# A change to a kernel

A Trainium2 kernel in raw Bass. Each change is traced through the code before it is run; then its result is given, and at the end why.

## The inputs

From the reference program:

~~~python
D_MODEL = 1024
BATCH = 1
SEQ = 512
DEPTH = 2
N_A_LAYERS = DEPTH // 2
N_B_LAYERS = DEPTH - N_A_LAYERS
HEAD_DIM = 64
ROPE_DIMS = HEAD_DIM // 4
ROPE_THETA = 500000.0
NORM_EPS = 1e-5
Q_BLOCK = 128
DIFF_HEADS = 6
DIFF_V_DIM = 2 * HEAD_DIM
DIFF_QK_WIDTH = DIFF_HEADS * 2 * HEAD_DIM
DIFF_V_WIDTH = DIFF_HEADS * DIFF_V_DIM
MEM_TOKENS = 256
MEM_HEADS = 4
MEM_Q_WIDTH = MEM_HEADS * HEAD_DIM
DIL_GROUPS = ((128, 1), (512, 4), (2048, 16))
DIL_HEADS = 12
DIL_BLOCK = 128
DIL_QK_WIDTH = len(DIL_GROUPS) * DIL_HEADS * HEAD_DIM
A_IN_WIDTH = 2 * DIFF_QK_WIDTH + DIFF_V_WIDTH + MEM_Q_WIDTH
B_IN_WIDTH = DIL_QK_WIDTH + MEM_Q_WIDTH
MIX_OUT_WIDTH = DIFF_V_WIDTH + MEM_Q_WIDTH
PEER_HEADS = 8
PEER_N_KEYS = 128
PEER_N_EXPERTS = PEER_N_KEYS ** 2
PEER_TOPK = 16
PEER_QUERY_DIM = 256
PEER_HALF = PEER_QUERY_DIM // 2
PEER_CHUNK = 128
kernel_name = "hybrid_diffattn_dilated_peer_yoco"
_drawn_inputs = setup_inputs
def setup_inputs(seed: int = 0) -> dict:
    key = jax.random.key(seed)
    ks = jax.random.split(key, 18)
    f32 = jnp.float32
    def nrm(k, shape, scale):
        return jax.random.normal(k, shape, f32) * scale
    def gain(k, shape):
        return 1.0 + 0.02 * jax.random.normal(k, shape, f32)
    D = D_MODEL
    return {
        "x": nrm(ks[0], (BATCH, SEQ, D), 1.0),
        "mem": nrm(ks[1], (BATCH, MEM_TOKENS, D), 1.0),
        "norm_mix": gain(ks[2], (DEPTH, D)),
        "a_w_in": nrm(ks[3], (N_A_LAYERS, D, A_IN_WIDTH), D ** -0.5),
        "a_lambda": nrm(ks[4], (N_A_LAYERS, 4, HEAD_DIM), 0.1),
        "a_subln": gain(ks[5], (N_A_LAYERS, DIFF_V_DIM)),
        "b_w_in": nrm(ks[6], (N_B_LAYERS, D, B_IN_WIDTH), D ** -0.5),
        "norm_mem": gain(ks[7], (DEPTH, D)),
        "w_mem_kv": nrm(ks[8], (DEPTH, D, 2 * MEM_Q_WIDTH), D ** -0.5),
        "w_out": nrm(ks[9], (DEPTH, MIX_OUT_WIDTH, D), MIX_OUT_WIDTH ** -0.5),
        "norm_ffn": gain(ks[10], (DEPTH, D)),
        "peer_wq": nrm(ks[11], (DEPTH, D, PEER_HEADS * PEER_QUERY_DIM), D ** -0.5),
        "peer_keys": nrm(ks[12], (DEPTH, PEER_HEADS, 2, PEER_N_KEYS, PEER_HALF), PEER_HALF ** -0.5),
        "peer_u": nrm(ks[13], (DEPTH, PEER_N_EXPERTS, D), D ** -0.5),
        "peer_v": nrm(ks[14], (DEPTH, PEER_N_EXPERTS, D), PEER_TOPK ** -0.5),
        "shared_norm": gain(ks[15], (D,)),
        "shared_w_kv": nrm(ks[16], (D, 2 * DIL_QK_WIDTH), D ** -0.5),
        "final_norm": gain(ks[17], (D,)),
    }
def setup_inputs(seed=0):
    import zlib
    import numpy as np
    out = dict(_drawn_inputs(seed))
    spreads = {}
    factors = {'a_lambda': 3.219,
     'norm_mem': 7.605,
     'shared_norm': 7.251,
     'final_norm': 8.28,
     'a_subln': 2.968,
     'norm_ffn': 2.975}
    for name, (base, spread) in spreads.items():
        noise = np.random.default_rng([zlib.crc32(name.encode()), seed]).standard_normal(out[name].shape)
        drawn = base * np.exp(spread * noise) if base else spread * noise
        out[name] = jnp.asarray(drawn.astype(out[name].dtype))
    for name, factor in factors.items():
        out[name] = (out[name] * factor).astype(out[name].dtype)
    return out
~~~

## The kernel

This version passes the check below. Parts that the changes do not touch are left out, as marked.

~~~python
import itertools
import math
from contextlib import ExitStack
import numpy as np
import concourse.bass as bass
from concourse import mybir
F32 = mybir.dt.float32
F32R = mybir.dt.float32r
BF16 = mybir.dt.bfloat16
F16 = mybir.dt.float16
U32 = mybir.dt.uint32
ALU = mybir.AluOpType
# ... lines 13 to 15 left out
P = 128
D = 1024
S = 512
M = 256
HD = 64
KC = D // P
TT = S // P
MT = M // P
# ... lines 24 to 26 left out
DIFF_HEADS = 6
# ... lines 28 to 39 left out
LOWEST = -3.4e38
# ... lines 41 to 45 left out
NR = 4
NH = 3
READY = 2
AHEAD = 2
SVK = 2
SVW = 384
SVP = 5
ROWS = [0, 1, 2, 3, 4, 6, 7, 5]
G_MIX0, G_MIX1, G_MEM0, G_MEM1, G_FFN0, G_FFN1, G_SHARED = range(7)
class Steps:
    def __init__(self, eng, sem):
        self.eng, self.sem, self.n, self.turn = eng, sem, 0, 0
# ... lines 58 to 68 left out
    def sb(self, name, shape, dt=F32, side=None):
        return self.ctx.enter_context(self.nc.sbuf_tensor(f"{self.name}_{name}", shape, dt, side=side))
    def ps(self, name, shape, dt=F32):
        return self.ctx.enter_context(self.nc.psum_tensor(f"{self.name}_{name}", shape, dt))
    def sem(self, name):
        self.sems.append(self.nc.alloc_semaphore(f"{self.name}_{name}"))
        return self.sems[-1]
# ... lines 76 to 83 left out
    at = p % SVP * SVK * SVW
# ... lines 85 to 89 left out
    tiles = TT
# ... lines 91 to 95 left out
        bank = st.ps("bank", [P, 4, 512])
        w_loaded = [st.sem(f"w_loaded{u}") for u in range(SVP)]
        next_loaded = [st.sem(f"next_loaded{n}") for n in range(AHEAD)]
        hi_ready, lo_ready, summed, moved, spread = [
            st.sem(s) for s in ("hi_ready", "lo_ready", "summed", "moved", "spread")]
# ... lines 101 to 104 left out
            def _(sp):
                for p in range(SVP, n_chunks * NS):
                    sp.wait_ge(lo_ready, (p - SVP + 1) * SVK)
                    sp.dma_start(shared_piece(raw, p), shared_source(w_dram, p)).then_inc(w_loaded[p % SVP], 16)
                sp.wait_ge(lo_ready, n_chunks * KC)
                for n in range(AHEAD):
                    sp.dma_start(raw[:, AHEAD + n, :].rearrange("p (k f) -> p k f", k=KC), next_w[n])\
                        .then_inc(next_loaded[n], 16)
                for n in range(AHEAD):
                    sp.wait_ge(next_loaded[n], 16)
# ... lines 115 to 148 left out
            def _(dve):
                def lower(c, k):
                    dve.wait_ge(hi_ready, c * KC + k + 1)
                    dve.scalar_tensor_tensor(out=w_lo[:, c % 2, k, :], in0=w_at(c, k), scalar=gain(k),
                                             in1=w_hi[:, c % 2, k, :].bitcast(F32), op0=ALU.mult,
                                             op1=ALU.subtract).then_inc(lo_ready, 1)
                for k in range(KC):
                    lower(0, k)
                for c in range(n_chunks):
                    for t in range(tiles):
                        if c + 1 < n_chunks:
                            lower(c + 1, 2 * t)
                            lower(c + 1, 2 * t + 1)
                        n = c * tiles + t
                        dve.wait_ge(summed, n + 1)
                        dve.tensor_copy(out(t, c), bank[:, n % 4, 0:cw]).then_inc(moved, 1)
def dilated_stage(nc, name, ident, ident_b, masks, h, w_dram, gain, rope, v, mem, mem_dram, o, mix_dram, raw, next_w, merge, split):
    HALF = 2 * P
    LEAD = MT
# ... lines 168 to 173 left out
    UNITS = DIL_END + EARLY
# ... lines 175 to 179 left out
    both, near, peak, below, share, total = merge
# ... lines 181 to 190 left out
    with Stage(nc, name) as st:
# ... lines 192 to 202 left out
        bank = st.ps("bank", [P, 2, 512])
        s_ps = st.ps("s_ps", [P, 2, 2, HALF])
        t_ps = st.ps("t_ps", [P, 2, 512])
        oT_ps = st.ps("oT_ps", [P, 4, P])
        o_ps = st.ps("o_ps", [P, 4, P])
        w_loaded = [st.sem(f"w_loaded{u}") for u in range(2)]
        next_loaded = [st.sem(f"next_loaded{n}") for n in range(AHEAD)]
        next_hi, next_lo = st.sem("next_hi"), st.sem("next_lo")
# ... lines 211 to 213 left out
            st.sem(s) for s in ("hi_ready", "lo_ready", "summed", "bank_free", "shuffled", "sin_ready", "rot_done",
                                "scored", "maxed", "biased", "exped", "turned", "t_moved", "valued", "copied",
                                "returned", "inverted", "o_moved", "near_stored", "near_loaded", "shifted", "cexped", "combined", "own",
                                "mem_k_loaded", "mem_v_loaded")]
# ... lines 218 to 225 left out
        with nc.Block() as block:
            @block.sync
            def _(sp):
                def load(m):
                    sp.dma_start(w[:, m % 2, :, :], w_dram[m]).then_inc(w_loaded[m % 2], 16)
# ... lines 231 to 257 left out
            def _(pool):
                pool.wait_ge(summed, TILES)
                for n in range(AHEAD):
                    pool.wait_ge(next_loaded[n], 16)
                    pool.tensor_copy(split[0][:, n, :], raw[:, n, :]).then_inc(next_hi, 1)
                    pool.wait_ge(next_hi, n + 1)
                    pool.tensor_tensor(split[1][:, n, :], raw[:, n, :], split[0][:, n, :].bitcast(F32),
                                       ALU.subtract).then_inc(next_lo, 1)
                pool.wait_ge(next_lo, AHEAD)
# ... lines 267 to 340 left out
                def turn(n):
                    pe.wait_ge(exped, n + 1)
                    if n:
                        pe.wait_ge(t_moved, n)
                    for hh in range(2):
                        for b in range(4):
                            mm = pe.transpose(t_ps[:, hh, b * P:(b + 1) * P],
                                              e[:, n % 2, hh, b // 2, (b % 2) * P:(b % 2 + 1) * P], ident[:, :])
                    mm.then_inc(turned, 1)
# ... lines 350 to 365 left out
            def _(act):
# ... lines 367 to 385 left out
                def exps(n):
# ... lines 387 to 389 left out
                    for hh in range(2):
                        for a in range(2):
                            fr = e[:, n % 2, hh, a, :] if is_dil(n) else score_banks(n)[:, hh, a, :]
                            ins = act.activation(e[:, n % 2, hh, a, :], fr, ACT.Exp,
# ... lines 394 to 416 left out
            def _(dve):
                step = Steps(dve, own)
                def lower(K):
                    m, k = K // KC, K % KC
                    dve.wait_ge(hi_ready, K + 1)
                    dve.scalar_tensor_tensor(out=w_lo[:, m % 2, k, :], in0=w[:, m % 2, k, :], scalar=gain(m, k),
                                             in1=w_hi[:, m % 2, k, :].bitcast(F32), op0=ALU.mult,
                                             op1=ALU.subtract).then_inc(lo_ready, 1)
# ... lines 425 to 436 left out
                def rotate(m):
                    dve.wait_ge(sin_ready, m - LEAD + 1)
                    dve.wait_ge(bank_free, m + 1)
                    i, slot = (m - LEAD) // 6, (m - LEAD) % 6
# ... lines 441 to 446 left out
                def maximum(n):
# ... lines 448 to 452 left out
                    if is_dil(n):
                        dve.wait_ge(turned, n - 1)
                        for hh in range(2):
                            for a in range(2):
                                ins = dve.tensor_tensor_reduce(
# ... lines 458 to 519 left out
                for s in range(UNITS + 4):
# ... lines 521 to 526 left out
                    for K in range(first_step(s), first_step(s + 1)):
                        rope_turn(K)
                        if K + KC < KSTEPS:
                            lower(K + KC)
# ... lines 531 to 533 left out
                    if s >= 9 and (s - 9) % UP == 0 and (s - 9) // UP < PAIRS - 1:
                        shift((s - 9) // UP)
                    if s >= 10 and (s - 10) % UP == 0 and (s - 10) // UP < PAIRS - 1:
# ... lines 537 to 546 stand in the diff
        layer, kind, half = 1 - q // 4, q // 2 % 2, q % 2
# ... lines 548 to 555 stand in the diff
        ssq = st.sb("ssq", [P, MT + TT])
# ... lines 557 to 563 stand in the diff
        bank = st.ps("bank", [P, 4, 512])
        mem_loaded = [st.sem(f"mem_loaded{t}") for t in range(MT)]
        x_loaded = [st.sem(f"x_loaded{t}") for t in range(TT)]
        next_loaded = [st.sem(f"next_loaded{n}") for n in range(AHEAD)]
# ... lines 568 to 586 stand in the diff
                    sp.dma_start(memx[:, t, :], a["mem"][0][t * P:(t + 1) * P, :]).then_inc(mem_loaded[t], 16)
                sp.dma_start(ident[:, :], a["c_ident"]).then_inc(ident_loaded, 16)
                sp.dma_start(gains[:, :, :], a["gains"]).then_inc(gains_loaded, 16)
                for q in range(RP):
# ... lines 591 to 675 stand in the diff
                        act.wait_ge(mem_squared, MT)
                    else:
# ... lines 678 to 703 stand in the diff
                    dve.wait_ge(summed, n + 1)
                    dve.tensor_copy(to, bank[:, n % 4, 0:M]).then_inc(taken, 1)
                dve.memset(warm[:, 1:2], 0.0).then_inc(zeroed, 1)
                dve.wait_ge(mem_loaded[0], 16)
                dve.tensor_tensor_reduce(junk[:, 0, :], memx[:, 0, :], memx[:, 0, :], 1.0, 0.0, ALU.mult, ALU.add,
                                         ssq[:, 0:1]).then_inc(mem_squared, 1)
                dve.wait_ge(mem_squared, MT)
                dve.tensor_scalar(ssq[:, 0:MT], ssq[:, 0:MT], 1.0 / D, EPS, ALU.mult, ALU.add).then_inc(mem_meaned, 1)
                dve.wait_ge(mem_rooted, 1)
                dve.reciprocal(mrstd[:, :], ssq[:, 0:MT]).then_inc(inverted, 1)
                dve.wait_ge(inverted, 1)
                dve.wait_ge(ident_loaded, 16)
# ... lines 716 to 731 stand in the diff
                        dve.wait_ge(x_squared, 2)
                    dve.tensor_tensor_reduce(junk[:, 0, :], x[:, t, :], x[:, t, :], 1.0, 0.0, ALU.mult, ALU.add,
                                             ssq[:, MT + t:MT + t + 1]).then_inc(x_squared, 1)
# ... lines 735 to 755 stand in the diff
                    dve.tensor_copy(to, fr)
                for n in range(2):
                    dve.tensor_tensor_reduce(junk[:, 0, 0:HD], lam_rows[:, 2 * n * HD:(2 * n + 1) * HD],
                                             lam_rows[:, (2 * n + 1) * HD:(2 * n + 2) * HD], 1.0, 0.0,
                                             ALU.mult, ALU.add, dots[:, n:n + 1]).then_inc(dotted, 1)
                    dve.wait_ge(dotted, n + 1)
                dve.wait_ge(lam_exped, 1)
                step(dve.tensor_tensor(neg_lam, dots[:, 1:2], dots[:, 0:1], ALU.subtract))
# ... lines 764 to 770 stand in the diff
    CW = NA * P // 2
    HALF = 2 * P
    LEAD = MT
    QMEM = 2 * NA
    ITEMS = [("mem", 0), ("mem", 1), ("q", 0), ("k", 0), ("v", 0, 0), ("q", 1), ("v", 0, 1), ("k", 1), ("v", 0, 2),
             ("v", 0, 3), ("q", 2), ("k", 2), ("q", 3), ("v", 1, 0), ("k", 3), ("v", 1, 1), ("q", 4), ("k", 4),
             ("v", 1, 2), ("v", 1, 3), ("q", 5), ("k", 5)]
    KSTEPS = len(ITEMS) * KC
    TILE_ITEMS = [i for i, item in enumerate(ITEMS) if item[0] != "v"]
# ... lines 780 to 786 stand in the diff
    UNITS = [("mem", 0), ("mem", 1)] + [("diff", hd, t) for hd in range(NA - 1) for t in range(TT)]
    UNITS += [("mem", 2), ("diff", NA - 1, 0), ("mem", 3)] + [("diff", NA - 1, t) for t in range(1, TT)]
    NUNITS = len(UNITS)
    last_unit = {hd: max(n for n, u in enumerate(UNITS) if u[:2] == ("diff", hd)) for hd in range(NA)}
# ... lines 791 to 808 left out
    with Stage(nc, name) as st:
# ... lines 810 to 822 left out
        bank = st.ps("bank", [P, 2, 512])
        s_ps = st.ps("s_ps", [P, 2, 512])
        t_ps = st.ps("t_ps", [P, 2, 512])
        o_ps = st.ps("o_ps", [P, 2, 512])
        w_loaded = [st.sem(f"w_loaded{u}") for u in range(2)]
        next_loaded = [st.sem(f"next_loaded{n}") for n in range(AHEAD)]
        next_hi, next_lo = st.sem("next_hi"), st.sem("next_lo")
# ... lines 830 to 845 left out
        def score_banks(n):
            return bank if n >= LAST and (n - LAST) % 2 else s_ps
        def diff_scores(n):
            return score_banks(n)[:, :, 0:blocks(n) * P]
        with nc.Block() as block:
# ... lines 851 to 857 stand in the diff
                    load(q)
                    if q == 5:
                        sp.wait_ge(lo_ready, first_piece["v0"] + 4)
                        sp.dma_start(wv[:, :, :], w_tok[1]).then_inc(v_loaded, 16)
                for n in range(AHEAD):
                    sp.dma_start(raw[:, n, :], next_w[n]).then_inc(next_loaded[n], 16)
                for n in range(AHEAD):
                    sp.wait_ge(next_loaded[n], 16)
            @block.gpsimd
            def _(pool):
                for p in PREPS:
                    for s in range(pieces_of(p)):
                        pool.wait_ge(hi_ready, first_piece[p] + s + 1)
                        if p in ("v0", "v1"):
                            pool.tensor_tensor(v_piece(wv_lo, s), v_piece(wv, s), v_piece(wv_hi, s).bitcast(F32),
                                               ALU.subtract).then_inc(lo_ready, 1)
# ... lines 874 to 877 left out
                for n in range(AHEAD):
                    pool.wait_ge(next_loaded[n], 16)
                    pool.tensor_copy(split[0][:, n, :], raw[:, n, :]).then_inc(next_hi, 1)
                    pool.wait_ge(next_hi, n + 1)
                    pool.tensor_tensor(split[1][:, n, :], raw[:, n, :], split[0][:, n, :].bitcast(F32),
                                       ALU.subtract).then_inc(next_lo, 1)
                pool.wait_ge(next_lo, AHEAD)
            @block.tensor
            def _(pe):
                def product(K):
# ... lines 888 to 891 left out
                    if what[0] == "v":
                        c, t = what[1:]
                        if t == 0 and k % 2 == 0:
                            pe.wait_ge(lo_ready, first_piece[f"v{c}"] + k // 2 + 1)
                        at = slice(t * P, (t + 1) * P)
                        for s, (a, b) in enumerate(((h_hi, wv_hi), (h_hi, wv_lo), (h_lo, wv_hi))):
                            mm = pe.matmul(bank[:, i % 2, 0:CW], a[:, k, at], b[:, k, :],
# ... lines 899 to 905 stand in the diff
                                           start=(k == 0 and s == 0), stop=(k == KC - 1 and s == 2))
                    if k == KC - 1:
                        mm.then_inc(summed, 1)
                def scores(n):
# ... lines 910 to 914 left out
                    if is_diff(n):
                        _, hd, t = UNITS[n]
# ... lines 917 to 937 left out
                def turn(n):
# ... lines 939 to 951 left out
                def output(n):
# ... lines 953 to 955 left out
                    if is_diff(n):
                        _, hd, t = UNITS[n]
# ... lines 958 to 974 left out
                for s in range(NUNITS + 3):
# ... lines 976 to 984 left out
                    if 0 <= s - 2 < NUNITS:
                        turn(s - 2)
            @block.scalar
            def _(act):
                def prepare(p):
                    if p in ("v0", "v1"):
                        act.wait_ge(v_loaded, 16 * (1 + (p == "v1")))
                        if p == "v1":
                            act.wait_ge(summed, item_of[("v", 0, TT - 1)] + 1)
# ... lines 994 to 1002 stand in the diff
                    act.wait_ge(biased, n + 1)
                    if n >= 3:
                        act.wait_ge(turned, n - 2)
                    if is_diff(n):
                        width = blocks(n) * P
                        for p in range(2):
                            ins = act.activation(e[:, n % 3, p, 0:width], score_banks(n)[:, p, 0:width], ACT.Exp,
                                                 bias=stat[:, n, 1, p:p + 1], scale=SCALE,
                                                 accum_out=stat[:, n, 2, p:p + 1])
                    else:
                        for hh in range(2):
                            for a in range(2):
                                at, z = slice(a * HALF, (a + 1) * HALF), 2 * a + hh
                                ins = act.activation(e[:, n % 3, hh, at], score_banks(n)[:, hh, at], ACT.Exp,
                                                     bias=stat[:, n, 1, z:z + 1], scale=SCALE,
                                                     accum_out=stat[:, n, 2, z:z + 1])
                    ins.then_inc(exped, 1)
                def move_turned(n):
                    act.wait_ge(turned, n + 1)
# ... lines 1022 to 1024 left out
                    act.activation(eT[:, n % 2, 0:width], t_ps[:, :, :].rearrange("p a b -> p (a b)")[:, 0:width],
                                   ACT.Copy).then_inc(t_moved, 1)
                def root(i):
# ... lines 1028 to 1035 stand in the diff
                for s in range(NUNITS + 4):
                    if 0 <= s - 3 < NUNITS:
                        move_turned(s - 3)
                    if 0 <= s - 1 < NUNITS:
                        exps(s - 1)
                    if s < LAST:
                        for K in range(first_step(s), first_step(s + 1)):
                            if K % KC == 0:
                                for p in PREP_AT.get(K // KC, ()):
# ... lines 1045 to 1051 left out
            def _(dve):
# ... lines 1053 to 1078 left out
                def finish(n):
                    dve.wait_ge(valued, n + 1)
                    dve.wait_ge(inverted, n + 1)
                    if is_diff(n):
                        _, hd, t = UNITS[n]
# ... lines 1084 to 1178 left out
def out_stage(nc, name, ident, w_dram, q_dram, o, strided, o_gain, x_gain, x, rstd, h, ring, split, ss, merge, mix_dram, warm):
    HALF = D // 2
    BANKS = 4
    STRIDED_TO = DIL_HEADS * HD // P
    HEAD = DIFF_HEADS - 1
# ... lines 1184 to 1186 left out
    raw, hi, lo = ring
# ... lines 1188 to 1194 left out
        diag = st.sb("diag", [P, TT, P])
        t_ps = st.ps("t_ps", [P, BANKS, 512])
        bank = st.ps("bank", [P, 2, 2, 512])
# ... lines 1198 to 1212 left out
        def wait_w_lo(eng, k):
            if k < AHEAD:
                return
            if by_pool(k):
                eng.wait_ge(w_lo_pool, (k - AHEAD) // 2 + 1)
            else:
                eng.wait_ge(w_lo_dve, (k - AHEAD) // 2 + 1)
# ... lines 1220 to 1250 left out
            def _(pool):
                for k in range(AHEAD, KC):
                    if by_pool(k):
                        pool.wait_ge(w_hi_ready, k - AHEAD + 1)
                        pool.tensor_tensor(w_lo(k), raw[:, k % NR, :], w_hi(k).bitcast(F32),
                                           ALU.subtract).then_inc(w_lo_pool, 1)
# ... lines 1257 to 1273 left out
                def turn_x(t):
                    pe.wait_ge(diag_ready, t + 1)
                    for f in range(KC):
                        if t and f % 2 == 0:
                            pe.wait_ge(x_lo_ready, (t - 1) * BANKS + f // 2 + 1)
                        mm = pe.matmul(x_bank(f), x[:, t, f * P:(f + 1) * P], diag[:, t, :], start=True, stop=True)
                        if f % 2:
                            mm.then_inc(x_turned, 1)
# ... lines 1282 to 1303 left out
                def upper_w(k):
                    act.wait_ge(loaded[k % NR], 16 * loads(k))
                    act.activation(w_hi(k), raw[:, k % NR, :], ACT.Copy).then_inc(w_hi_ready, 1)
# ... lines 1307 to 1391 left out
                def lower_w(k):
                    dve.wait_ge(w_hi_ready, k - AHEAD + 1)
                    dve.tensor_tensor(w_lo(k), raw[:, k % NR, :], w_hi(k).bitcast(F32),
                                      ALU.subtract).then_inc(w_lo_dve, 1)
# ... lines 1396 to 1452 left out
NQ = 2 * HEADS
# ... lines 1454 to 1457 left out
TD = TT - 1
SD = TD * P
NTD = SD // TB
def peer_stage(nc, name, ident, iota16, iota2, h, ring, src, x, rstd, rows_of, drams, warm, final=None, next_w=None):
# ... lines 1462 to 1464 left out
    PIECES = 2
# ... lines 1466 to 1475 left out
    wq, keys, u_dram, v_dram = src
    u_rows, v_rows, gain_row = rows_of
    g_dram, h_dram, x_dram = drams
    x_hi, x_lo = h
    raw, hi, lo = ring
# ... lines 1481 to 1522 left out
    with Stage(nc, name) as st:
# ... lines 1524 to 1565 left out
            t_ps = early.ps("t_ps", [P, 512])
# ... lines 1567 to 1575 left out
        diag = st.sb("diag", [P, TT, P])
        bank = st.ps("bank", [P, TD, 2, 512])
        turn_ps = st.ps("turn_ps", [P, 2, 512])
        next_loaded = [st.sem(f"next_loaded{p}") for p in range(SVP if next_w is not None else 0)]
# ... lines 1580 to 1621 left out
        with nc.Block() as block:
            @block.sync
            def _(sp):
                def load(n):
                    wait_lo(sp, n - NR)
                    sp.dma_start(raw[:, n % NR, :], block_source(n)).then_inc(loaded[n % NR], 16)
# ... lines 1628 to 1688 left out
                def lower(m):
                    pool.wait_ge(hi_ready, m + 1 - READY)
                    pool.tensor_tensor(lo[:, m % NH, :], raw[:, m % NR, :], hi[:, m % NH, :].bitcast(F32),
                                       ALU.subtract).then_inc(lo_pool, 1)
# ... lines 1693 to 1785 left out
                def turn_x(t):
                    pe.wait_ge(diag_ready, t + 1)
                    if t == 0:
                        pe.wait_ge(taken, FRONT)
                    for f in range(KC):
                        if t and f % 4 == 0:
                            pe.wait_ge(x_lo_ready, 2 * (t - 1) + f // 4 + 1)
                        mm = pe.matmul(turn_ps[:, f // 4, (f % 4) * P:(f % 4 + 1) * P], x[:, t, f * P:(f + 1) * P],
                                       diag[:, t, :], start=True, stop=True)
                        if f % 4 == 3:
                            mm.then_inc(x_turned, 1)
# ... lines 1797 to 1863 left out
                def upper_w(c):
                    if c >= 2:
                        act.wait_ge(summed, FRONT + CH * (c - 1))
                    for s in range(2):
                        act.wait_ge(weighted, 2 * c + s + 1)
                        act.activation(half_of(w_hi, c, s), half_of(w_raw, c, s), ACT.Copy).then_inc(w_hi_ready, 1)
# ... lines 1870 to 1912 left out
            def _(dve):
# ... lines 1914 to 2049 left out
                def lower(m):
                    dve.wait_ge(hi_ready, m + 1 - READY)
                    dve.tensor_tensor(lo[:, m % NH, :], raw[:, m % NR, :], hi[:, m % NH, :].bitcast(F32),
                                      ALU.subtract).then_inc(lo_dve, 1)
# ... lines 2054 to 2083 left out
                def lower_w(c, s):
                    dve.wait_ge(w_hi_ready, 2 * c + s + 1)
                    dve.tensor_tensor(half_of(w_lo, c, s), half_of(w_raw, c, s), half_of(w_hi, c, s).bitcast(F32),
                                      ALU.subtract).then_inc(w_lo_ready, 1)
# ... lines 2088 to 2164 left out
def trunk(nc, a, out):
    with ExitStack() as ctx:
        def sb(name, shape, dt=F32):
            return ctx.enter_context(nc.sbuf_tensor(name, shape, dt))
# ... lines 2169 to 2177 left out
        gains = sb("gains", [P, 7, KC])
        subln = sb("subln", [P, 2])
        rstd = sb("rstd", [P, TT])
        neg_lam = sb("neg_lam", [P, 1])
        warm = sb("warm", [P, 16])
        raw = sb("raw", [P, NR, D])
# ... lines 2184 to 2188 left out
        mem_dram = nc.dram_tensor("mem_kv", (P, 2, MT, M), F32).ap()
        def peer_ring(st, side=None):
            return raw, st.sb("hi", [P, NH, D], F32R, side), st.sb("lo", [P, NH, D], F32R, side)
        def mix_out(layer, o, strided, o_gain, ring, split, ss=None, merge=None):
            out_stage(nc, f"o{layer}", ident, a[f"w_out{layer}"], a[f"w_peer_q{layer}"], o, strided, o_gain,
                      lambda f: gains[:, G_FFN0 + layer, f:f + 1], x, rstd, h, ring, split, ss, merge, mix_dram, warm)
        def peer(layer, ring, final=None, next_w=None):
            src = (a[f"w_peer_q{layer}"], a[f"keys{layer}"], a[f"u{layer}"], a[f"v{layer}"])
            peer_stage(nc, f"p{layer}", ident, iota_row[:, 0:TOPK], iota2, h, ring, src, x, rstd,
                       (a[f"u_rows{layer}"], a[f"v_rows{layer}"], a[f"ffn{layer}"].broadcast_to([P, D])), (g_dram, h_dram, x_dram),
                       warm[:, 4 + 6 * layer:10 + 6 * layer], final, next_w)
# ... lines 2200 to 2205 stand in the diff
                lam_rows = st2.sb("lam_rows", [P, 4 * HD])
                front_stage(nc, a, (ident, [
                    (iota_row[:, :], a["c_iota"]), (cos[:, :], a["c_cos"]), (sin[:, :], a["c_sin"]),
                    (subln[:, 0:1], a["subln"]), (wide[:, :], a["c_causal"]), (wide_masks[:, :, :], a["c_masks"]),
                    (lam_rows[:, :], a["lam"].broadcast_to([P, 4 * HD])),
                ], [
# ... lines 2212 to 2220 stand in the diff
            peer_st = Stage(nc, "peer0")
            ring = peer_ring(peer_st, "right")
            mix_out(0, o, False, lambda f: subln[:, 1:2] if f < DIFF_HEADS else None, ring, split, ss)
        peer(0, ring, next_w=a["w_shared_v"])
        peer_st.ctx.close()
        with Stage(nc, "layer1") as st:
            mem = (st.sb("mem_kT", [P, MT, M], side="right"), st.sb("mem_v", [P, MT, M], side="right"))
# ... lines 2228 to 2232 left out
            with Stage(nc, "dil") as st2:
# ... lines 2234 to 2236 left out
                split = [st.sb("w" + n, [P, AHEAD, D], F32R, side="right")[:, :, :] for n in ("_hi", "_lo")]
# ... lines 2238 to 2286 left out
        at = [(g * DIL_HEADS + 2 * i) * HD for g in range(3)]
# ... lines 2288 to 2321 left out
~~~

## The check

Each version is built for the chip and then run in the instruction-level simulator with its race detector on. The run must end, and the outputs must be finite and agree with the reference within bounds. A version can fail by a data race, a semaphore race, a deadlock, NaN or inf, wrong values, a read of memory that it has not written, or a refusal by the build. The simulator fills memory that was never written with NaN and refuses most reads of bytes that still belong to an earlier tile.

## Change 1, to the kernel above

~~~diff
--- before.py
+++ after.py
@@ -537,10 +537,13 @@
                         combine((s - 10) // UP)
                 dve.wait_ge(combined, PAIRS - 1)
                 dve.wait_ge(o_moved, UNITS)
-def front_stage(nc, a, consts, x, gains, rstd, h, mem0, mem_dram, raw, next_w, warm):
+def front_stage(nc, a, consts, x, gains, rstd, h, mem0, mem_dram, raw, next_w, split, warm):
     PIECE = KC * P
     PIECES = 8
     RP = NR
+    RW = 6
+    AHEAD_F = 3
+    EARLY_F = KC // 2
     x_hi, x_lo = h
     ident, loads, narrowed, lam_rows, neg_lam = consts
     def piece_source(q):
@@ -548,8 +551,8 @@
         if kind == 0:
             return a[f"w_mem_k{layer}"][half]
         return a[f"w_mem_v{layer}"][0][:, half * (KC // 2):(half + 1) * (KC // 2), :]
-    def flat(t):
-        return t.rearrange("p a b -> p (a b)")
+    def by_vector(q):
+        return q == 1
     with Stage(nc, "front") as st:
         memx = st.sb("memx", [P, MT, D])
         junk = st.sb("junk", [P, 2, D])
@@ -557,7 +560,7 @@
         mrstd = st.sb("mrstd", [P, MT])
         diag = st.sb("diag", [P, MT + TT, P])
         mem = [[st.sb(f"mem{layer}_{n}", [P, KC, M], F32R) for n in range(2)] for layer in range(2)]
-        w = [st.sb(f"w{n}", [P, PIECES, PIECE], F32R) for n in range(2)]
+        w = [st.sb(f"w{n}", [P, RW, PIECE], F32R) for n in range(2)]
         mem1 = st.sb("mem1", [P, 2, MT, M])
         dots = st.sb("dots", [P, 2])
         t_ps = st.ps("t_ps", [P, 4, 512])
@@ -568,19 +571,29 @@
         raw_loaded = [st.sem(f"raw_loaded{q}") for q in range(RP)]
         ident_loaded, gains_loaded = st.sem("ident_loaded"), st.sem("gains_loaded")
         loaded = [st.sem(f"loaded{n}") for n in range(len(loads))]
-        (mem_squared, x_squared, mem_meaned, x_meaned, mem_rooted, x_rooted, inverted, diag_ready, turned, hi_ready,
-         moved, w_hi_ready, w_lo_ready, summed, taken, stored, dotted, lam_exped, zeroed, own) = [st.sem(s) for s in (
+        mem_hi_ready = [st.sem(f"mem_hi_ready{layer}") for layer in range(2)]
+        mem_lo_ready = [st.sem(f"mem_lo_ready{layer}") for layer in range(2)]
+        (mem_squared, x_squared, mem_meaned, x_meaned, mem_rooted, x_rooted, inverted, diag_ready, mem_turned, x_turned,
+         x_hi_ready, x_lo_ready, w_hi_ready, w_lo_pool, w_lo_dve, next_hi, next_lo, summed, taken, stored, dotted,
+         lam_exped, zeroed, own) = [st.sem(s) for s in (
              "mem_squared", "x_squared", "mem_meaned", "x_meaned", "mem_rooted", "x_rooted", "inverted", "diag_ready",
-             "turned", "hi_ready", "moved", "w_hi_ready", "w_lo_ready", "summed", "taken", "stored", "dotted",
-             "lam_exped", "zeroed", "own")]
+             "mem_turned", "x_turned", "x_hi_ready", "x_lo_ready", "w_hi_ready", "w_lo_pool", "w_lo_dve", "next_hi",
+             "next_lo", "summed", "taken", "stored", "dotted", "lam_exped", "zeroed", "own")]
         def slot(q):
             return (q + AHEAD) % RP
+        def wait_w_lo(eng, q):
+            if by_vector(q):
+                eng.wait_ge(w_lo_dve, 1)
+            else:
+                eng.wait_ge(w_lo_pool, sum(not by_vector(p) for p in range(q + 1)))
+        def mem_bank(f):
+            return t_ps[:, f // 2, f % 2 * M:(f % 2 + 1) * M]
         with nc.Block() as block:
             @block.sync
             def _(sp):
                 def load(q):
                     if q >= RP:
-                        sp.wait_ge(w_lo_ready, q - RP + 1)
+                        wait_w_lo(sp, q - RP)
                     sp.dma_start(raw[:, slot(q), :].rearrange("p (k f) -> p k f", k=piece_source(q).shape[1]),
                                  piece_source(q)).then_inc(raw_loaded[q % RP], 16)
                 for t in range(MT):
@@ -591,85 +604,122 @@
                     load(q)
                 for t in range(TT):
                     sp.dma_start(x[:, t, :], a["x"][0][t * P:(t + 1) * P, :]).then_inc(x_loaded[t], 16)
+                for q in range(RP, PIECES):
+                    load(q)
                 for (to, fr), sem in zip(loads, loaded):
                     sp.dma_start(to, fr).then_inc(sem, 16)
-                for q in range(RP, PIECES):
-                    load(q)
+                for n in range(AHEAD):
+                    wait_w_lo(sp, PIECES - RP + n)
+                    sp.dma_start(raw[:, slot(n), :].rearrange("p (k f) -> p k f", k=KC), next_w[n])\
+                        .then_inc(next_loaded[n], 16)
                 sp.wait_ge(taken, 4)
                 sp.dma_start(mem_dram, mem1[:, :, :, :]).then_inc(stored, 16)
-                for n in range(AHEAD):
-                    sp.wait_ge(w_lo_ready, PIECES - RP + n + 1)
-                    sp.dma_start(raw[:, slot(n), :].rearrange("p (k f) -> p k f", k=KC), next_w[n])\
-                        .then_inc(next_loaded[n], 16)
                 sp.wait_ge(stored, 16)
                 for n in range(AHEAD):
                     sp.wait_ge(next_loaded[n], 16)
+            @block.gpsimd
+            def _(pool):
+                for q in range(PIECES):
+                    if by_vector(q):
+                        continue
+                    pool.wait_ge(w_hi_ready, q + 1)
+                    pool.tensor_tensor(w[1][:, q % RW, :], raw[:, slot(q), :], w[0][:, q % RW, :].bitcast(F32),
+                                       ALU.subtract).then_inc(w_lo_pool, 1)
+                for n in range(AHEAD):
+                    pool.wait_ge(next_hi, n + 1)
+                    pool.tensor_tensor(split[1][:, n, :], raw[:, slot(n), :], split[0][:, n, :].bitcast(F32),
+                                       ALU.subtract).then_inc(next_lo, 1)
+                pool.wait_ge(next_lo, AHEAD)
             @block.tensor
             def _(pe):
-                def turn(f, tiles, first, n):
-                    if n >= 4:
-                        pe.wait_ge(moved, n - 3)
-                    for t, tile in enumerate(tiles):
+                def turn_mem(f):
+                    for t in range(MT):
                         if f == 0:
-                            pe.wait_ge(diag_ready, first + t + 1)
-                        mm = pe.matmul(t_ps[:, n % 4, t * P:(t + 1) * P], tile[:, f * P:(f + 1) * P],
-                                       diag[:, first + t, :], start=True, stop=True)
-                    mm.then_inc(turned, 1)
-                def keys(layer, m):
-                    n = 4 * layer + m
-                    pe.wait_ge(w_lo_ready, 4 * layer + m + 1)
-                    if n >= 4:
-                        pe.wait_ge(taken, n - 3)
-                    for k in range(KC):
-                        at = slice(m * PIECE + k * P, m * PIECE + (k + 1) * P)
+                            pe.wait_ge(diag_ready, t + 1)
+                        mm = pe.matmul(mem_bank(f)[:, t * P:(t + 1) * P], memx[:, t, f * P:(f + 1) * P],
+                                       diag[:, t, :], start=True, stop=True)
+                    mm.then_inc(mem_turned, 1)
+                def turn_x(f):
+                    if f == 0:
+                        pe.wait_ge(mem_lo_ready[0], KC)
+                        pe.wait_ge(mem_lo_ready[1], KC)
+                    if f >= 4:
+                        pe.wait_ge(x_lo_ready, f - 3)
+                    for t in range(TT):
+                        if f == 0:
+                            pe.wait_ge(diag_ready, MT + t + 1)
+                        mm = pe.matmul(t_ps[:, f % 4, t * P:(t + 1) * P], x[:, t, f * P:(f + 1) * P],
+                                       diag[:, MT + t, :], start=True, stop=True)
+                    mm.then_inc(x_turned, 1)
+                def keys(layer, k):
+                    pe.wait_ge(mem_lo_ready[layer], k + 1)
+                    for m in range(MT):
+                        n = 4 * layer + m
+                        q = 4 * layer + m
+                        if k == 0:
+                            wait_w_lo(pe, q)
+                            if layer:
+                                pe.wait_ge(taken, n - 3)
                         for s, (u, b) in enumerate(((0, 0), (1, 0), (0, 1))):
-                            mm = pe.matmul(bank[:, n % 4, 0:M], w[u][:, 4 * layer + m, k * P:(k + 1) * P],
+                            mm = pe.matmul(bank[:, n % 4, 0:M], w[u][:, q % RW, k * P:(k + 1) * P],
                                            mem[layer][b][:, k, :], start=(k == 0 and s == 0),
                                            stop=(k == KC - 1 and s == 2))
-                    mm.then_inc(summed, 1)
+                        if k == KC - 1:
+                            mm.then_inc(summed, 1)
                 def values(layer, t):
                     n = 4 * layer + 2 + t
-                    pe.wait_ge(w_lo_ready, 4 * layer + 4)
-                    if n >= 4:
+                    if layer:
                         pe.wait_ge(taken, n - 3)
                     for k in range(KC):
                         q, at = 4 * layer + 2 + k // (KC // 2), k % (KC // 2) * M
+                        if t == 0 and k % (KC // 2) == 0:
+                            wait_w_lo(pe, q)
                         for s, (u, b) in enumerate(((0, 0), (1, 0), (0, 1))):
                             mm = pe.matmul(bank[:, n % 4, 0:M], mem[layer][b][:, k, t * P:(t + 1) * P],
-                                           w[u][:, q, at:at + M], start=(k == 0 and s == 0),
+                                           w[u][:, q % RW, at:at + M], start=(k == 0 and s == 0),
                                            stop=(k == KC - 1 and s == 2))
                     mm.then_inc(summed, 1)
                 pe.wait_ge(ident_loaded, 16)
-                for f in range(KC):
-                    turn(f, [memx[:, t, :] for t in range(MT)], 0, f)
-                pe.wait_ge(moved, KC)
-                for layer in range(2):
-                    for m in range(MT):
-                        keys(layer, m)
+                for layer, turn in enumerate((turn_mem, turn_x)):
+                    for f in range(AHEAD_F):
+                        turn(f)
+                    for k in range(KC):
+                        keys(layer, k)
+                        if k + AHEAD_F < KC:
+                            turn(k + AHEAD_F)
                     for t in range(MT):
                         values(layer, t)
-                    if layer == 0:
-                        for f in range(KC):
-                            turn(f, [x[:, t, :] for t in range(TT)], MT, KC + f)
             @block.scalar
             def _(act):
                 def upper_w(q):
                     act.wait_ge(raw_loaded[q % RP], 16 * (q // RP + 1))
-                    act.activation(w[0][:, q, :], raw[:, slot(q), :], ACT.Copy).then_inc(w_hi_ready, 1)
+                    if q >= RW:
+                        act.wait_ge(summed, q - RW + 1)
+                    act.activation(w[0][:, q % RW, :], raw[:, slot(q), :], ACT.Copy).then_inc(w_hi_ready, 1)
+                def upper_mem(layer, f):
+                    act.wait_ge(mem_turned, f + 1)
+                    act.activation(mem[layer][0][:, f, :], mem_bank(f), ACT.Copy,
+                                   scale=gains[:, G_MEM1 - layer, f:f + 1]).then_inc(mem_hi_ready[layer], 1)
+                def upper_next(n):
+                    act.wait_ge(next_loaded[n], 16)
+                    act.activation(split[0][:, n, :], raw[:, slot(n), :], ACT.Copy).then_inc(next_hi, 1)
                 act.wait_ge(zeroed, 1)
                 act.activation(warm[:, 0:1], warm[:, 1:2], ACT.Sqrt)
                 act.wait_ge(mem_loaded[1], 16)
                 act.activation(junk[:, 1, :], memx[:, 1, :], ACT.Square, accum_out=ssq[:, 1:2]).then_inc(mem_squared, 1)
                 act.wait_ge(mem_meaned, 1)
                 act.activation(ssq[:, 0:MT], ssq[:, 0:MT], ACT.Sqrt).then_inc(mem_rooted, 1)
+                upper_w(0)
+                upper_w(1)
                 act.wait_ge(gains_loaded, 16)
                 for f in range(KC):
-                    act.wait_ge(turned, f + 1)
-                    for layer in range(2):
-                        act.activation(mem[layer][0][:, f, :], t_ps[:, f % 4, 0:M], ACT.Copy,
-                                       scale=gains[:, G_MEM1 - layer, f:f + 1]).then_inc(hi_ready, 1)
-                    if f % 2:
-                        upper_w(f // 2)
+                    upper_mem(0, f)
+                    if f == 3:
+                        upper_w(2)
+                    if f == 5:
+                        upper_w(3)
+                    if f >= KC - EARLY_F:
+                        upper_mem(1, f - (KC - EARLY_F))
                 for n, t in enumerate((1, 3)):
                     act.wait_ge(x_loaded[t], 16)
                     if n == 0:
@@ -678,26 +728,34 @@
                         act.wait_ge(x_squared, 2)
                     act.activation(junk[:, 1, :], x[:, t, :], ACT.Square,
                                    accum_out=ssq[:, MT + t:MT + t + 1]).then_inc(x_squared, 1)
+                for f in range(EARLY_F, KC):
+                    upper_mem(1, f)
                 act.wait_ge(x_meaned, 1)
                 act.activation(ssq[:, MT:MT + TT], ssq[:, MT:MT + TT], ACT.Sqrt).then_inc(x_rooted, 1)
+                upper_w(4)
+                upper_w(5)
                 for f in range(KC):
-                    act.wait_ge(turned, KC + f + 1)
+                    act.wait_ge(x_turned, f + 1)
                     act.activation(x_hi[:, f, :], t_ps[:, f % 4, :], ACT.Copy,
-                                   scale=gains[:, G_MIX0, f:f + 1]).then_inc(hi_ready, 1)
-                    if f % 2:
-                        upper_w(RP + f // 2)
+                                   scale=gains[:, G_MIX0, f:f + 1]).then_inc(x_hi_ready, 1)
+                    if f == 1:
+                        upper_w(6)
+                    if f == 3:
+                        upper_w(7)
+                for n in range(AHEAD):
+                    upper_next(n)
                 act.wait_ge(dotted, 2)
                 act.activation(dots[:, :], dots[:, :], ACT.Exp).then_inc(lam_exped, 1)
             @block.vector
             def _(dve):
                 step = Steps(dve, own)
-                def lower_w(q):
-                    dve.wait_ge(w_hi_ready, q + 1)
-                    dve.tensor_tensor(w[1][:, q, :], raw[:, slot(q), :], w[0][:, q, :].bitcast(F32),
-                                      ALU.subtract).then_inc(w_lo_ready, 1)
                 def lower(lo, hi, fr, gain):
                     return dve.scalar_tensor_tensor(out=lo, in0=fr, scalar=gain, in1=hi.bitcast(F32), op0=ALU.mult,
                                                     op1=ALU.subtract)
+                def lower_mem(layer, f):
+                    dve.wait_ge(mem_hi_ready[layer], f + 1)
+                    lower(mem[layer][1][:, f, :], mem[layer][0][:, f, :], mem_bank(f),
+                          gains[:, G_MEM1 - layer, f:f + 1]).then_inc(mem_lo_ready[layer], 1)
                 def take(n):
                     layer, kind, t = n // 4, n // 2 % 2, n % 2
                     to = mem0[kind][:, t, :] if layer else mem1[:, kind, t, :]
@@ -716,16 +774,14 @@
                 for m in range(MT):
                     dve.tensor_scalar(diag[:, m, :], ident[:, :], mrstd[:, m:m + 1], None,
                                       ALU.mult).then_inc(diag_ready, 1)
+                dve.wait_ge(w_hi_ready, 2)
+                dve.tensor_tensor(w[1][:, 1, :], raw[:, slot(1), :], w[0][:, 1, :].bitcast(F32),
+                                  ALU.subtract).then_inc(w_lo_dve, 1)
                 dve.wait_ge(gains_loaded, 16)
                 for f in range(KC):
-                    dve.wait_ge(hi_ready, 2 * f + 2)
-                    for layer in range(2):
-                        ins = lower(mem[layer][1][:, f, :], mem[layer][0][:, f, :], t_ps[:, f % 4, 0:M],
-                                    gains[:, G_MEM1 - layer, f:f + 1])
-                        if layer:
-                            ins.then_inc(moved, 1)
-                    if f % 2:
-                        lower_w(f // 2)
+                    lower_mem(0, f)
+                    if f >= KC - EARLY_F:
+                        lower_mem(1, f - (KC - EARLY_F))
                 for n, t in enumerate((0, 2)):
                     dve.wait_ge(x_loaded[t], 16)
                     if n:
@@ -735,21 +791,20 @@
                 dve.wait_ge(x_squared, TT)
                 dve.tensor_scalar(ssq[:, MT:MT + TT], ssq[:, MT:MT + TT], 1.0 / D, EPS, ALU.mult,
                                   ALU.add).then_inc(x_meaned, 1)
-                for n in range(2):
-                    take(n)
+                for f in range(EARLY_F, KC):
+                    lower_mem(1, f)
                 dve.wait_ge(x_rooted, 1)
                 dve.reciprocal(rstd[:, :], ssq[:, MT:MT + TT]).then_inc(inverted, 1)
                 dve.wait_ge(inverted, 2)
                 for t in range(TT):
                     dve.tensor_scalar(diag[:, MT + t, :], ident[:, :], rstd[:, t:t + 1], None,
                                       ALU.mult).then_inc(diag_ready, 1)
-                for n in range(2, 4):
+                for n in range(4):
                     take(n)
                 for f in range(KC):
-                    dve.wait_ge(hi_ready, 2 * KC + f + 1)
-                    lower(x_lo[:, f, :], x_hi[:, f, :], t_ps[:, f % 4, :], gains[:, G_MIX0, f:f + 1]).then_inc(moved, 1)
-                    if f % 2:
-                        lower_w(RP + f // 2)
+                    dve.wait_ge(x_hi_ready, f + 1)
+                    lower(x_lo[:, f, :], x_hi[:, f, :], t_ps[:, f % 4, :], gains[:, G_MIX0, f:f + 1])\
+                        .then_inc(x_lo_ready, 1)
                 for sem in loaded:
                     dve.wait_ge(sem, 16)
                 for to, fr in narrowed:
@@ -764,7 +819,7 @@
                 step(dve.tensor_scalar(neg_lam, neg_lam, -LAMBDA_INIT, None, ALU.add))
                 for n in range(4, 8):
                     take(n)
-                dve.wait_ge(moved, 2 * KC)
+                dve.wait_ge(x_lo_ready, KC)
                 dve.wait_ge(taken, 8)
 def first_mix_stage(nc, name, ident, ident_b, causal, h, w_feat, w_tok, rope, mem, o, neg_lam, subln, raw, next_w, ss, split, warm):
     NA = DIFF_HEADS
@@ -780,7 +835,7 @@
     item_of = {item: i for i, item in enumerate(ITEMS)}
     PREP_AT = {1: [2], 2: [3, "v0"], 3: [4], 4: [5], 6: [6], 8: [7], 10: ["v1"], 11: [8], 12: [9], 13: [10], 15: [11],
                17: [12], 18: [13]}
-    PREPS = [0, 1] + [p for i in sorted(PREP_AT) for p in PREP_AT[i]]
+    PREPS = [p for i in sorted(PREP_AT) for p in PREP_AT[i]]
     def pieces_of(p):
         return 4 if p in ("v0", "v1") else 2
     first_piece = {p: sum(pieces_of(z) for z in PREPS[:n]) for n, p in enumerate(PREPS)}
@@ -851,7 +906,8 @@
             @block.sync
             def _(sp):
                 def load(q):
-                    sp.wait_ge(lo_ready, first_piece[q - 2] + 2)
+                    if q >= 2 * AHEAD:
+                        sp.wait_ge(lo_ready, first_piece[q - 2] + 2)
                     sp.dma_start(w[:, q % 2, :, :], tile_source(q)).then_inc(w_loaded[q % 2], 16)
                 sp.dma_start(wv[:, :, :], w_tok[0]).then_inc(v_loaded, 16)
                 for q in range(2, len(TILE_ITEMS)):
@@ -899,7 +955,7 @@
                                            start=(k == 0 and s == 0), stop=(k == KC - 1 and s == 2))
                     else:
                         q = TILE_ITEMS.index(i)
-                        if k % (KC // 2) == 0:
+                        if q >= AHEAD and k % (KC // 2) == 0:
                             pe.wait_ge(lo_ready, first_piece[q] + k // (KC // 2) + 1)
                         for s, (a, b) in enumerate(((w_hi, h_hi), (w_lo, h_hi), (w_hi, h_lo))):
                             mm = pe.matmul(bank[:, i % 2, :], a[:, q % 2, k, :], b[:, k, :],
@@ -994,9 +1050,8 @@
                         for s in range(4):
                             act.activation(v_piece(wv_hi, s), v_piece(wv, s), ACT.Copy).then_inc(hi_ready, 1)
                         return
-                    if p >= 2:
-                        act.wait_ge(w_loaded[p % 2], 16 * (p // 2))
-                        act.wait_ge(summed, TILE_ITEMS[p - 2] + 1)
+                    act.wait_ge(w_loaded[p % 2], 16 * (p // 2))
+                    act.wait_ge(summed, TILE_ITEMS[p - 2] + 1)
                     for s in range(2):
                         act.activation(tile_half(w_hi, p, s), tile_half(w, p, s), ACT.Copy).then_inc(hi_ready, 1)
                 def exps(n):
@@ -1028,8 +1083,6 @@
                     act.wait_ge(meaned, i + 1)
                     at = slice(NORMS[i][0], NORMS[i][-1] + 1)
                     act.activation(ss[:, at, :], ss[:, at, :], ACT.Sqrt).then_inc(rooted, 1)
-                for p in (0, 1):
-                    prepare(p)
                 for i in range(LEAD):
                     for p in PREP_AT.get(i, ()):
                         prepare(p)
@@ -2200,6 +2253,7 @@
         h = [ctx.enter_context(nc.sbuf_tensor("h" + part, [P, KC, S], F32R, side="right")) for part in ("_hi", "_lo")]
         with Stage(nc, "layer0") as st:
             mem0 = [st.sb(name, [P, MT, M]) for name in ("mem_kT", "mem_v")]
+            split = [st.sb("w" + n, [P, AHEAD, D], F32R)[:, :, :] for n in ("_hi", "_lo")]
             with Stage(nc, "start") as st2:
                 wide = st2.sb("wide", [P, P])
                 wide_masks = st2.sb("wide_masks", [P, 2, 4 * P])
@@ -2212,9 +2266,8 @@
                     (causal[:, :], wide[:, :]), (ident_b[:, :], ident[:, :]), (masks[:, :, :], wide_masks[:, :, :]),
                     (iota2[:, :, :], iota_row[:, :].unsqueeze(2).broadcast_to([P, NK, 2])),
                 ], lam_rows, neg_lam[:, :]), x, gains, rstd, h, mem0, mem_dram,
-                            raw, a["w_a_feat"][2 * DIFF_HEADS:2 * DIFF_HEADS + AHEAD], warm)
+                            raw, a["w_a_feat"][2 * DIFF_HEADS:2 * DIFF_HEADS + AHEAD], split, warm)
             o = st.sb("o", [P, TT, D])
-            split = [st.sb("w" + n, [P, AHEAD, D], F32R)[:, :, :] for n in ("_hi", "_lo")]
             ss = st.sb("ss", [P, P])[:, 0:DIFF_HEADS * TT].rearrange("p (h t) -> p h t", t=TT)
             first_mix_stage(nc, "ma", ident, ident_b, causal, h, a["w_a_feat"], a["w_a_tok"], (cos, sin), mem0, o,
                             neg_lam[:, :], subln, raw, a["w_out0"], ss, split, warm)
~~~

### Trace

1. Hunks in order.
- Signature and constants: `split` added; `RW = 6`, `AHEAD_F = 3`, `EARLY_F = 4`; `by_vector(q)` is true for q = 1 only; unused `flat` removed.
- `w`: two arrays shrink from 8 pieces to 6, index `q % RW`.
- Semaphores: `hi_ready`, `moved`, `w_lo_ready` and `turned` are split by use; `next_hi` and `next_lo` are added. `mem_bank(f)` is `t_ps[:, f // 2, f % 2 * M : ...]`.
- Sync: loads 4 to 7 precede the constants; `next_w` loads precede the mem store.
- Pool: new block, low parts of every piece but 1, and `split[1]`.
- PE: `turn_mem`, `turn_x`, `keys` by k, `values`; turns run interleaved with keys.
- ACT and DVE: new order of high and low parts; `upper_next` writes `split[0]`.
- first_mix: pieces 0 and 1 leave `PREPS`; waits for q < 2 are dropped.
- trunk: `split` is allocated before the start stage.

2. Space. `w` loses 2 arrays × 2 pieces × 4096 B = 16384 B per partition. `split` adds 2 × 2 × 1024 × 4 = 16384 B. The front's sum is unchanged. `split` stays open through first_mix and `mix_out`. Closed.

3. Raw ring. `slot(q)` is (q + 2) % 4. `load(4)` writes slot 2, last used by q = 0, after `w_lo_pool` ≥ 1. `load(5)` waits `w_lo_dve` ≥ 1. `load(6)` waits pool ≥ 2 (q = 0, 2) and `load(7)` pool ≥ 3. Next loads n = 0, 1 reuse slots 2 and 3 after pool ≥ 4 and 5, the low parts of q = 4 and 5. Each low part waited for `w_hi_ready`, so ACT's read is over too. `raw_loaded[0]` reaches 16, then 32 only after ACT consumed the first. Closed.

4. Is a piece of `w` overwritten while PE needs it? q = 6 takes slot 0 after `summed` ≥ 1; `keys(0, 7)` with m = 0 raises it to 1 and is the last reader of q = 0. q = 7 takes slot 1 after `summed` ≥ 2, m = 1's increment. Pool writes `w[1]` only after that high part. Layer 1 reads q = 4, 5 in slots 4, 5 after pool ≥ 4, 5, and values read slots 0, 1 after pool ≥ 6, 7. Closed by `act.wait_ge(summed, q - RW + 1)`.

5. Output banks. Layer 0 uses banks 0 to 3 for n = 0 to 3. Layer 1's n = 4 waits `taken` ≥ 1, up to n = 7 with `taken` ≥ 4. The interleaved groups m = 0 and m = 1 are in different banks, so neither `start` clears the other's bits. `t_ps` is separate. Closed.

6. Can the order deadlock? PE issues turns 0 to 2, then `keys(0, 0)` waits `mem_lo_ready[0]` ≥ 1 and the low parts of q = 0, 1. ACT has done `upper_w(0)` and `upper_w(1)`; DVE makes low part 1 before its mem loop. Middle trip: ACT f = 4 needs `mem_turned` ≥ 5, which follows `keys(0, 1)`, needing `mem_lo_ready[0]` ≥ 2. Last: `mem_turned` = 8 follows `keys(0, 4)`. The values need q = 2 and 3, prepared after ACT f = 3 and 5. `turn_x(0)` waits 8 on both mem counters; both engines finish f = 4 to 7 of layer 1 before needing `x_turned`. DVE's takes 0 to 3 need layer 0 only. ACT's `upper_w(6)` and `upper_w(7)` need layer 0 sums. Then `turn_x(3)` needs `w_lo_pool` ≥ 5 through `keys(1, 0)`, and ACT did pieces 4, 5 before the x loop. No cycle.

7. Hand-over of `split`. ACT writes `split[0][:, n, :]` after `next_loaded[n]`; Pool subtracts after `next_hi` ≥ n + 1 and waits `next_lo` ≥ 2. In first_mix, `PREPS` starts at 2, so `first_piece[2]` = 0, `first_piece[3]` = 2, and "v0" = 4. `load(2)` needs no wait, since the front's Pool read that raw slot before its last wait. `load(4)` waits `lo_ready` ≥ 2. ACT's `prepare(2)` waits `w_loaded[0]` ≥ 16 and `summed` ≥ 1, and PE's item 0 needs neither. The binding of `w_hi` and `w_lo` inside first_mix is in lines 791 to 808, left out; the printed lines show no conflict.

8. Is the new `mem_bank` layout safe by address? f = 0 is bank 0 columns 0:256, f = 1 bank 0 columns 256:512, f = 2 bank 1 columns 0:256, f = 7 bank 3 columns 256:512. All eight are distinct, so layer 1 may read late, and `turn_x(0)` waits for both layers. By bytes there is no overlap.

9. Is it safe by bank? The Trainium skill's PSUM page states that two engines on one bank and quadrant at once raise a collision, at disjoint columns and for two reads as well, so guarding must go by bank. All 128 partitions are used here, so every quadrant is shared.
- PE against ACT: `turn_mem(0)` raises `mem_turned` to 1 and PE goes straight to `turn_mem(1)`, writing bank 0's right half. ACT's `act.wait_ge(mem_turned, f + 1)` for f = 0 passes at 1 and reads bank 0's left half. Nothing orders that read with the second write. ACT's two piece copies beforehand may keep this pair apart in time on some schedules, but do not order it.
- Next pair: `turn_mem(3)` writes bank 1's right half. It follows `keys(0, 0)`, which waited only for `mem_lo_ready[0]` ≥ 1. ACT's read for f = 2 of bank 1's left half needs only `mem_turned` ≥ 3, reached already. These are unordered and close in time. The same holds for `turn_mem(5)` with f = 4 and `turn_mem(7)` with f = 6.

10. ACT against DVE. After `mem_hi_ready[0]` = 1, DVE runs `lower_mem(0, 0)` on bank 0 while ACT runs `upper_mem(0, 1)` on bank 0. DVE waits only `mem_hi_ready[0]` ≥ 1, and ACT waits on no DVE counter. Both read 256 columns of one bank. Could the wait on `mem_turned` ≥ 2 delay ACT? No: `turn_mem(1)` precedes `keys(0, 0)` and needs no low part. The two reads are therefore released almost together. The removed layout put f and f + 1 in different banks (`t_ps[:, f % 4, 0:M]`), and its turns reused a bank only after `moved`. `turn_x` keeps one bank per f and is clean.

11. Weighing. The rings, counts, space and `split` hand-over close. What remains is `mem_bank`, which packs two turns into one bank while the semaphores count single turns. PE writes with ACT reads, and ACT reads with DVE reads, touch one PSUM bank with nothing between them. The ACT and DVE pair at f = 1 and f = 0 is met early and on nearly every schedule. The remaining doubt is whether the detector counts disjoint columns of a bank as a conflict; values would be right if it does not. The forecast is a race over a PSUM bank.

Verdict before the run: it fails with a data race (chance of passing: 36 in 100).

### Result

The version failed with a data race.

~~~text
PsumBankConflict: PSUM bank conflict (core 0): Activation READ(front_t_ps) and the earlier PE WRITE(front_t_ps) both use PSUM bank 0, partitions 0-31, and nothing orders them: the earlier instruction is PE instruction #4 and engine Activation is only synchronized with PE instructions through #2.
Prior Instruction I-117 :  PE Matmult out=[dt.float32@front_t_ps_set+384:[[2048, 128], [1, 128]]] in=[dt.float32@front_diag_set+128:[[768, 128], [1, 128]], dt.float32@front_memx_set+1152:[[2048, 128], [1, 128]]] start_tensor_calc=True stop_tensor_calc=True tile_size=(128, 128) tile_position=(0, 0)  update:S[front_mem_turned]++1
Current Instruction I-406 : ACT Activation wait:S[front_mem_turned]>=1 out=[dt.float32r@front_mem0_0_set:[[2048, 128], [1, 256]]] in=[dt.float32@front_t_ps_set:[[2048, 128], [1, 256]], 0, dt.float32@gains_set+24:[[56, 128], [1, 1]], 0] func=ActivationFunctionType.Copy  update:S[front_mem_hi_ready0]++1
~~~

## Trying a fix

Step 9's first pair: PE #4 (I-117, `t_ps` +384, `memx` +1152) is `turn_mem(1)` with t = 1; I-406 is `upper_mem(0, 0)`, synchronized only through PE #2, both on bank 0. A repair must also cover step 10's reads without making turns wait for layer 1's late reads.

~~~diff
--- before.py
+++ after.py
@@ -588,5 +588,5 @@
                 eng.wait_ge(w_lo_pool, sum(not by_vector(p) for p in range(q + 1)))
         def mem_bank(f):
-            return t_ps[:, f // 2, f % 2 * M:(f % 2 + 1) * M]
+            return t_ps[:, f % 4, f // 4 * M:(f // 4 + 1) * M]
         with nc.Block() as block:
             @block.sync
@@ -699,4 +699,8 @@
                 def upper_mem(layer, f):
                     act.wait_ge(mem_turned, f + 1)
+                    if layer and f < EARLY_F:
+                        act.wait_ge(mem_lo_ready[0], EARLY_F + f + 1)
+                    elif layer:
+                        act.wait_ge(mem_lo_ready[1], f - EARLY_F + 1)
                     act.activation(mem[layer][0][:, f, :], mem_bank(f), ACT.Copy,
                                    scale=gains[:, G_MEM1 - layer, f:f + 1]).then_inc(mem_hi_ready[layer], 1)
~~~

Turns f and f + 4 now share a bank. `turn_mem(f)` for f ≥ 4 follows `mem_lo_ready[0]` ≥ f - 2, past both reads of f - 4. ACT's layer 1 reads wait for DVE's preceding read of that bank: `lower_mem(0, f + 4)`, then `lower_mem(1, f - 4)`. Each precedes DVE's matching layer 1 read, so no cycle appears. All eight regions stay distinct. The chief doubt is a hidden fault in `w_hi` and `w_lo` of `first_mix_stage`, bound in left-out lines. Chance of passing: 83 in 100.

The patched version passed the check.

The run confirms that the bank layout and ACT's waits together pass the check; neither was run alone, and the patched version was not run on a chip. The patch cures the fault and keeps the interleaved turns. It gives up ACT's freedom to read for layer 1 while DVE still reads the same bank. An explicit `mem_lo_ready[0]` wait in `turn_mem` could also state the order that the waits in `keys` now supply.

## Why change 1 failed

The deciding rule, in the message and on the Trainium skill's PSUM page, is that two engines may not use one bank and quadrant unordered, even at disjoint columns. Before the change, DVE waited for both of ACT's reads of a turn through `hi_ready`, neighbouring turns had different banks, and PE reused a bank only after `moved`.

A chip is exposed too: the page measured a TensorE write against a ScalarE read there as `PSUM_COLLISION` on 20 of 20 executes with overlapping streams, and says that colliding readers mostly get wrong data.

The trace in hindsight. Step 9 decided it; its first pair is the reported one. One statement of step 9 is wrong. Step 9 says `keys(0, 0)` "waited only for `mem_lo_ready[0]` ≥ 1"; at k = 0 it also runs `wait_w_lo` for q = 0 and 1, as step 6 says, though neither orders ACT's read for f = 2. Step 11 expects the ACT and DVE pair at f = 1 and f = 0 early; the message names PE's turn 1 write against ACT's f = 0 read, so the run neither confirms nor refutes that. "On nearly every schedule" was not run.

The result settles that the detector counts disjoint columns of one bank. Step 7's `load(2)` claim and its view of `w_hi` and `w_lo` rest on left-out bindings. The ACT and DVE pair is real in the failing version's code; the patched version puts f = 0 and f = 1 in different banks and orders the layer 1 reads.

To carry over. When a change packs two transposes or matmul outputs into one PSUM bank, check every wait by bank and quadrant: where they share a quadrant, either the count that releases a reader must also cover the neighbour's write, or that write must wait for the read, as `turn_mem(f)` for f ≥ 4 does in the patched version. Two reading engines need an order as well.
